# A change to a kernel

A Trainium2 kernel in Tile. Each change is traced through the code before it is run; then its result is given, and at the end why.

## The inputs

From the reference program:

~~~python
D_MODEL = 1024
BATCH = 1
SEQ = 256
DEPTH = 2
N_BRANCH = 4
MIX_W = D_MODEL // N_BRANCH
HEAD_DIM = 64
CONV_A_K = 31
NA_HEADS = MIX_W // HEAD_DIM
NA_ROWS = 8
NA_COLS = 16
GRID_W = 64
DIL_HEADS = MIX_W // HEAD_DIM
DIL_PAIRS = ((128, 1), (512, 4), (2048, 16))
SWA_Q_HEADS = MIX_W // HEAD_DIM
SWA_KV_HEADS = SWA_Q_HEADS // 2
SWA_WINDOW = 128
Q_BLOCK = 128
ROPE_THETA = 500000.0
ROPE_DIMS = HEAD_DIM // 4
D_FF = 2816
FFN_CONV_K = 3
EPS = 1e-6
NEG_INF = -1e30
IN_SIZES = (
    N_BRANCH * D_MODEL,
    2 * MIX_W,
    3 * NA_HEADS * HEAD_DIM,
    3 * DIL_HEADS * HEAD_DIM,
    SWA_Q_HEADS * HEAD_DIM,
    2 * SWA_KV_HEADS * HEAD_DIM,
)
N_IN = sum(IN_SIZES)
IN_SPLITS = [int(s) for s in np.cumsum(IN_SIZES)[:-1]]
CTX_LEN = 256
N_MOD = 9
D_MIX = 1024
F_GROUPS = 4
F_GROUP_DIM = 64
F_W = F_GROUPS * F_GROUP_DIM
CONV_HEADS = 4
CONV_HEAD_DIM = 64
CONV_W = CONV_HEADS * CONV_HEAD_DIM
CONV_K = 3
MLA_HEADS = 8
QK_NOPE = 64
QK_ROPE = 32
V_DIM = 64
OFF_F = 0
def setup_inputs(seed=0):
    out = dict(first_inputs(seed))
    for name, value in second_inputs(seed + 1).items():
        if name != "x":
            out[name + "_2"] = value
    return out
def setup_inputs(seed=0):
    import zlib
    import numpy as np
    out = dict(_drawn_inputs(seed))
    spreads = {}
    factors = {'g_mix': 3.826,
     'gate_b': 8.0,
     'a_conv_b': 5.487,
     'a_ln_g': 4.441,
     'a_ln_b': 8.0,
     'na_qn': 8.0,
     'na_kn': 8.0,
     'na_rpb': 3.624,
     'dil_qn': 8.0,
     'dil_kn': 8.0,
     'swa_qn': 8.0,
     'swa_kn': 8.0,
     'swa_sink': 8.0,
     'g_ffn': 2.687,
     'ffn_conv_b': 5.36,
     'ctx_2': 5.291,
     'ffn1_norm_2': 8.0,
     'mix_norm_2': 7.998,
     'q_norm_2': 64.0,
     'w_uq_2': 2.941,
     'kv_norm_2': 64.0,
     'ffn2_norm_2': 64.0,
     'final_norm_2': 8.162}
    for name, (base, spread) in spreads.items():
        noise = np.random.default_rng([zlib.crc32(name.encode()), seed]).standard_normal(out[name].shape)
        drawn = base * np.exp(spread * noise) if base else spread * noise
        out[name] = __import__('jax').numpy.asarray(drawn.astype(out[name].dtype))
    for name, factor in factors.items():
        out[name] = (out[name] * factor).astype(out[name].dtype)
    return out
~~~

## The kernel

This version passes the check below. Parts that the changes do not touch are left out, as marked.

~~~python
import math
from contextlib import ExitStack
import numpy as np
import concourse.bass as bass
import concourse.tile as tile
from concourse import mybir
from concourse.masks import make_identity
F32 = mybir.dt.float32
F32R = mybir.dt.float32r
BF16 = mybir.dt.bfloat16
AF = mybir.ActivationFunctionType
ALU = mybir.AluOpType
AX = mybir.AxisListType
P = 128
D = 1024
KD = 8
T = 256
DFF = 2816
KF = DFF // P
HF = KF // 2
LAYERS = 2
EPS = 1e-6
NEG = -1e30
ATT_SCALE = 96.0 ** -0.5
_C1 = {}
_C2 = {}
def _columns(table, widths):
    o = 0
    for name, n in widths:
        table[name] = (o, n)
        o += n
    return o
N1 = _columns(_C1, [
    ("fw", 132), ("fb", 44), ("gate_b", 32), ("cw", 62), ("cb", 2), ("lng", 2), ("lnb", 2), ("qkg", 11), ("sink", 4),
])
NF = 176
N2 = _columns(_C2, [
    ("n1", 8), ("nm", 8), ("n2", 8), ("fin", 8), ("qn", 3), ("kvn", 2), ("b_mod", 72), ("cw", 6),
])
def _cols(v):
    return v.reshape(-1, P).T
def _wtiles(w, cols):
    k, n = w.shape
    return w.reshape(k // P, P, n // cols, cols).transpose(2, 1, 0, 3)
def _qk_gain(g, rope):
    a = np.array(g, np.float32)
    if rope:
        a[:16] = 1.0
    return np.concatenate([a, a])
def host_arrays(inp):
    f = {k: np.asarray(v) for k, v in inp.items()}
    o = {}
    o["xT"] = f["x"][0].T.reshape(KD, P, T).transpose(1, 0, 2)
    o["cT"] = f["ctx_2"][0].T.reshape(KD, P, T).transpose(1, 0, 2)
    o["cond"] = np.stack([
        np.broadcast_to(f["c_2"][0], (P, D)), np.broadcast_to(f["c_ctx_2"], (P, D))], 1)
    sw = 6144 + np.concatenate([np.arange(64) + 64 * h for h in (0, 2, 1, 3)])
    w = f["w_in"]
    qkv = np.concatenate([w[:, :, 4608:6144], w[:, :, sw], w[:, :, 6400:6656]], 2)
    o["w1q"] = qkv.reshape(LAYERS, 4, 2, P, 4, 512).transpose(0, 4, 1, 3, 2, 5)
    a_in = w[:, :, 4096:4608].reshape(LAYERS, D, 2, 2, P).transpose(0, 1, 3, 2, 4).reshape(LAYERS, D, 512)
    o["w1a"] = np.stack([_wtiles(a_in[l], P) for l in range(LAYERS)])
    o["w1g"] = np.stack([_wtiles(w[l, :, :4096], P) for l in range(LAYERS)])
    o["w1b"] = f["w_branch"].reshape(LAYERS, 4, 2, P, 2, 512).transpose(0, 1, 4, 3, 2, 5)
    o["w1o"] = np.stack([_wtiles(f["w_out"][l], P) for l in range(LAYERS)])
    def ups(wu):
        pairs = wu.reshape(LAYERS, D, 2, KF, P).transpose(0, 1, 3, 2, 4).reshape(LAYERS, D, 2 * DFF)
        return np.stack([_wtiles(pairs[l], P) for l in range(LAYERS)])
    def downs(wd):
        return wd.reshape(LAYERS, 2, HF, P, KD, P).transpose(0, 1, 4, 3, 2, 5)
    o["w1u"] = ups(f["w_up"])
    o["w1d"] = downs(f["w_down"])
    o["w2u1"], o["w2d1"] = ups(f["ffn1_w_in_2"]), downs(f["ffn1_w_out_2"])
    o["w2u2"], o["w2d2"] = ups(f["ffn2_w_in_2"]), downs(f["ffn2_w_out_2"])
    o["wm"] = f["w_mod_2"].reshape(LAYERS, D, 72, P).transpose(0, 2, 3, 1)
    kr = 1664 + np.arange(32)
    krs = 1664 + (np.arange(32) ^ 8)
    order = np.concatenate([
        np.arange(1408, 1664), kr, kr, krs, krs, np.arange(1024, 1408), np.arange(0, 256),
        np.arange(512, 640), np.arange(768, 896), np.arange(640, 768), np.arange(896, 1024),
        np.arange(256, 512)])
    w2 = f["w_in_2"][:, :, order]
    o["w2i"] = np.stack([_wtiles(w2[l], P) for l in range(LAYERS)])
    uq = np.concatenate([
        np.concatenate([96 * h + np.arange(96), 96 * h + 64 + (np.arange(32) ^ 8)]) for h in range(8)])
    o["w2uq"] = f["w_uq_2"][:, :, uq].reshape(LAYERS, 3, P, 4, 256).transpose(0, 3, 2, 1, 4)
    ukv = np.concatenate([
        np.concatenate([128 * h + np.arange(64) for h in range(8)]),
        np.concatenate([128 * h + 64 + np.arange(64) for h in range(8)])])
    o["w2kv"] = f["w_ukv_2"][:, :, ukv].reshape(LAYERS, 2, P, 2, 512).transpose(0, 3, 2, 1, 4)
    o["w2o"] = np.stack([_wtiles(f["w_out_2"][l], P) for l in range(LAYERS)])
    p1 = np.zeros((LAYERS, P, N1), np.float32)
    p2 = np.zeros((LAYERS, P, N2), np.float32)
    def put(t, table, name, l, v):
        s, n = table[name]
        t[l, :, s:s + n] = v
    g16 = np.zeros((LAYERS, P, 2, 14, 16), np.float32)
    for l in range(LAYERS):
        put(p1, _C1, "gate_b", l, _cols(f["gate_b"][l].reshape(-1)))
        put(p1, _C1, "cw", l, _cols(f["a_conv_w"][l].reshape(-1)))
        put(p1, _C1, "cb", l, _cols(f["a_conv_b"][l]))
        put(p1, _C1, "lng", l, _cols(f["a_ln_g"][l]))
# ... lines 103 to 166 left out
class Net:
    def __init__(self, tc, ctx, aps, out):
        self.tc, self.nc, self.ctx, self.a, self.out = tc, tc.nc, ctx, aps, out
        pool = lambda name, bufs=1, **kw: ctx.enter_context(tc.tile_pool(name=name, bufs=bufs, **kw))
        self.const = pool("const")
        self.big = pool("big")
        self.psum = pool("psum", 8, space=bass.MemoryType.PSUM)
        self.mods = []
        self.hold = -1
        self.p_second = None
        self.nid = 0
        self.phase = ""
        self.gt = {}
    def nm(self, s):
        self.nid += 1
        return f"{self.phase}{s}{self.nid}"
    def t(self, tag, shape, bufs, dt=F32, pool=None):
        return (pool or self.big).tile(shape, dt, tag=tag, bufs=bufs, name=self.nm(tag))
    def ps(self, tag="ps", bufs=4):
        return self.psum.tile([P, 512], F32, tag=tag, bufs=bufs, name=self.nm(tag))
    def psc(self):
        return self.ps("sc", 2)
    def ptp(self):
        return self.ps("tp", 2)
    def f1(self):
        return self.t("f1", [P, 256], 4)
    def nq(self):
        return self.t("nq", [P, 256], 2)
    def f2(self):
        if self.p_second:
            return self.t("f2", [P, 512], 3, pool=self.p_second)
        return self.t("f2", [P, 512], 4, pool=self.p_first)
    def r4(self, *shape, more=False):
        if more:
            x = self.t("r4b", [P, 1028], 4, F32R, pool=self.p_second)
        else:
            x = self.t("r4", [P, 1028], 15, F32R)
        n = 1
        for v in shape:
            n *= v
        x = x[:, :n]
        if shape:
            names = "abcd"[:len(shape)]
            x = x.rearrange(f"p ({' '.join(names)}) -> p {' '.join(names)}",
                            **{n: s for n, s in zip(names[1:], shape[1:])})
        return x
    def raw(self, src):
        a, b = src.shape[1:]
        x = self.t("raw", [P, 1024], 4)[:, :a * b].rearrange("p (a b) -> p a b", a=a)
        self.nc.sync.dma_start(x, src)
        return x
    def weights(self, src, raw=None):
        a, b = src.shape[1:]
        x = self.raw(src) if raw is None else raw
        hi = self.t("whi", [P, 1024], 4, F32R)[:, :a * b].rearrange("p (a b) -> p a b", a=a)
        lo = self.t("wlo", [P, 1024], 4, F32R)[:, :a * b].rearrange("p (a b) -> p a b", a=a)
        if self.hold == 0:
            with self.tc.issue_after(self.root[0].ins), self.tc.issue_after(self.root[1].ins):
                self.split = self.parts(hi, lo, x)[1]
        else:
            self.split = self.parts(hi, lo, x)[1]
        self.hold -= 1
        return hi, lo
    def weights_half(self, src):
        x = self.raw(src)
        w = self.t("wm", [P, D], 2, F32R).rearrange("p (h a b) -> p h a b", h=2, a=4)
        self.parts(w[:, 0], w[:, 1], x)
        return w[:, 0], w[:, 1]
    def parts(self, hi, lo, src):
        act = self.nc.scalar.copy(hi, src)
        return act, self.nc.vector.tensor_tensor(lo, src, hi, ALU.subtract)
    def mm3(self, ps, L, R, st, sp):
        mm = self.nc.tensor.matmul
        mm(ps, L[0], R[0], start=st, stop=False)
        mm(ps, L[0], R[1], start=False, stop=False)
        mm(ps, L[1], R[0], start=False, stop=sp)
# ... lines 243 to 255 left out
    def norm_fin(self, st, w=256, f=1.0):
        nc = self.nc
        ps = self.ptp()[:, :w]
        nc.tensor.matmul(ps, self.ones, st["S"], start=True, stop=False)
        nc.tensor.matmul(ps, self.ones, st["q"], start=False, stop=True)
        return self.rsqrt(ps, w, f)
    def rsqrt(self, ps, w, f=1.0):
# ... lines 263 to 275 left out
    def setup(self):
        nc, c = self.nc, self.const
        self.ident = c.tile([P, P], F32, name="ident")
        make_identity(nc, self.ident)
        self.ones = c.tile([P, P], F32, name="ones")
        nc.vector.memset(self.ones, 1.0 / D)
        self.eps_sq = c.tile([P, 1], F32, name="eps_sq")
        nc.vector.memset(self.eps_sq, 1.0 / EPS ** 2)
        self.eps = c.tile([P, 1], F32, name="eps")
        nc.scalar.activation(self.eps, self.eps_sq, AF.Abs_reciprocal_sqrt)
        self.xs = c.tile([P, KD, T], F32, name="xs")
        gx = c.tile([P, 32], F32, name="gx")
# ... lines 288 to 290 left out
        for l in range(LAYERS):
            self.g["g_mix", l] = gx[:, 16 * l:16 * l + 8]
            self.g["g_ffn", l] = gx[:, 16 * l + 8:16 * l + 16]
        self.first = []
        self.gain = self.g["g_mix", 0]
        for i in range(4):
# ... lines 297 to 299 left out
            if i < 2:
                self.first.append(self.weights(self.a["w1q"][0, 0, i], raw))
            for d in (2 * i, 2 * i + 1):
                self.gained(d)
        for q in (2, 3):
            self.first.append(self.weights(self.a["w1q"][0, 0, q]))
        self.M = [[[c.tile([P, 24], F32, name=f"M{l}{s}{i}") for i in range(3)] for s in range(2)] for l in range(LAYERS)]
        self.A, self.B, self.G = {}, {}, {}
    def setup_later(self):
# ... lines 309 to 312 left out
        self.pf = c.tile([P, LAYERS, NF], F32, name="pf")
        nc.sync.dma_start(self.pf, p1[:, :, 0:NF])
        self.p2 = c.tile([P, LAYERS, N2], F32, name="p2")
        nc.sync.dma_start(self.p2, self.a["p2"].rearrange("l p n -> p l n"))
        self.cond = c.tile([P, 2, D], F32, name="cond")
# ... lines 318 to 335 left out
    def ctx_root(self):
        st = {}
        for i in range(2):
            x = self.raw(self.a["cT"][:, 4 * i:4 * i + 4, :])
            for j in range(4):
                self.norm_add(st, 4 * i + j, KD, x[:, j, :])
        self.Rc = self.t("Rc", [P, T], 1, pool=self.const)
        self.nc.vector.tensor_copy(self.Rc, self.norm_fin(st))
    def warm(self, after):
        x = self.t("warm", [P, 1], 2, pool=self.const)
        with self.tc.issue_after(after.ins):
            self.nc.scalar.activation(x, self.eps_sq, AF.Abs_reciprocal_sqrt)
        self.eps = x
    def c1(self, l, name, i, n=1):
        o = _C1[name][0] + i
        return self.pf[:, l, o:o + n] if o < NF else self.p1[:, l, o - NF:o - NF + n]
    def c2(self, l, name, i, n=1):
        o, _ = _C2[name]
        return self.p2[:, l, o + i:o + i + n]
    def queue_mods(self):
        for l in range(LAYERS):
            for step in range(3):
                for j in range(24):
                    for s in range(1 if l == 1 and 24 * step + j >= 40 else 2):
                        self.mods.append((l, step, j, s))
    def mod_step(self, n, upto=(LAYERS,)):
        nc = self.nc
        with self.tc.issue_after(self.split.ins):
            while n and self.mods and self.mods[0] < upto:
                n -= 1
                l, step, j, s = self.mods.pop(0)
                if s == 0:
                    self.wm = self.t("wm", [P, D], 2)
                    nc.sync.dma_start(self.wm, self.a["wm"][l, 24 * step + j])
                junk = self.t("junk", [P, D], 1, BF16)
                nc.vector.scalar_tensor_tensor(junk, self.wm, 1.0, self.cond[:, s, :], ALU.mult, ALU.mult,
                                               accum_out=self.M[l][s][step][:, j:j + 1])
    def mod_in(self, l, step):
# ... lines 374 to 376 left out
        for s in range(2):
# ... lines 378 to 380 left out
            M = self.M[l][s][step]
            nc.vector.tensor_tensor(self.BB[:, :, s], M[:, 0:8], self.c2(l, "b_mod", 24 * step, 8), ALU.add)
            A = self.t("MA", [P, 8], 4, pool=self.p_second)
# ... lines 384 to 386 left out
    def mod_out(self, l, step):
        nc = self.nc
        self.mod_step(999, (l, step, 24))
        for s in range(2):
            if s == 1 and l == 1 and step >= 1:
                continue
            G = self.t("MG", [P, 8], 4, pool=self.p_second)
            nc.vector.tensor_tensor(G, self.M[l][s][step][:, 16:24], self.c2(l, "b_mod", 24 * step + 16, 8), ALU.add)
            if step != 1:
                nc.vector.tensor_scalar(G, G, 0.5, None, ALU.mult)
            self.G[s] = G
    def h1(self, gain, R):
        nc = self.nc
        for k in range(KD):
            if k % 2 == 0:
                pair = self.r4(2, 2, T)
            f = self.f1()
            nc.vector.scalar_tensor_tensor(f, self.xs[:, k, :], gain[:, k:k + 1], R, ALU.mult, ALU.mult)
            self.parts(pair[:, k % 2, 0, :], pair[:, k % 2, 1, :], f)
            yield pair[:, k % 2, 0, :], pair[:, k % 2, 1, :]
    def add_x(self, st, d, ps, f=1.0):
        last = self.nc.vector.scalar_tensor_tensor(self.xs[:, d, :], ps, f, self.xs[:, d, :], ALU.mult, ALU.add)
        self.norm_add(st, d, KD, self.xs[:, d, :])
        if self.gain is not None:
            self.gained(d)
        return last
    def gained(self, d):
        if d == 0:
            self.pre = []
        if d % 2 == 0:
            self.pair = self.r4(2, 2, T)
        hi, lo = self.pair[:, d % 2, 0, :], self.pair[:, d % 2, 1, :]
        g = self.gain[:, d:d + 1]
        self.nc.scalar.activation(hi, self.xs[:, d, :], AF.Copy, scale=g)
        self.nc.vector.scalar_tensor_tensor(lo, self.xs[:, d, :], g, hi, ALU.mult, ALU.subtract)
        self.pre.append((hi, lo))
    def mix1(self, l, R):
        nc, a = self.nc, self.a
        big = self.p_first
# ... lines 426 to 429 left out
        def rope_tables():
            if l == 0:
                self.rope1 = self.t("rope1", [P, 2, 2, 16], 1, pool=big)
                nc.sync.dma_start(self.rope1, a["rope1"])
            g16 = self.f2()[:, :448].rearrange("p (a b c) -> p a b c", a=2, b=14)
            nc.sync.dma_start(g16, a["g16"][l])
            for tt in range(2):
                for cs in range(2):
                    nc.vector.tensor_tensor(rt[:, tt, cs], g16[:, cs],
                                            self.rope1[:, tt, cs, :].unsqueeze(1).to_broadcast([P, 14, 16]), ALU.mult)
        self.phase = "qkv"
        QK = [[self.t("gt", [P, 4 * T], 4, pool=big)[:, :n].rearrange("p (a b) -> p a b", b=64) for n in (1024, 384)]
              for _ in range(2)]
        V = [self.t("V1", [P, 2, 640], 2, F32R, pool=big) for _ in range(2)]
# ... lines 444 to 446 left out
        def headnorm(lo, n, rope):
# ... lines 448 to 456 left out
            for tt in range(2):
                x = QK[tt][lo // 16][:, lo % 16:lo % 16 + n, :]
                nc.vector.tensor_tensor(x, x, b[:, tt, :].unsqueeze(2).to_broadcast([P, n, 64]), ALU.mult)
                if rope:
# ... lines 461 to 465 left out
                    nc.vector.tensor_tensor(x[:, :, 0:16], t1, t2, ALU.add)
        pairs = [self.r4(2, 2, T) for _ in range(6)]
        qkT = {}
        def to_heads(i):
            self.phase = "tr"
            ps = self.ptp()[:, :T]
            for tt in range(2):
                x = QK[tt][i // 8][:, 2 * (i % 8):2 * (i % 8) + 2, :].rearrange("p a b -> p (a b)")
                nc.tensor.transpose(ps[:, tt * P:tt * P + P], x, self.ident)
            g = self.c1(l, "qkg", i)
            hi, lo = pairs[i // 2][:, i % 2, 0, :], pairs[i // 2][:, i % 2, 1, :]
            nc.scalar.activation(hi, ps, AF.Copy, scale=g)
            nc.vector.scalar_tensor_tensor(lo, ps, g, hi, ALU.mult, ALU.subtract)
            qkT[i] = (hi, lo)
        first = self.first
        pieces = self.h1(self.g["g_mix", l], R)
        h = []
        for c in range(4):
            self.phase = "qkv"
            first = first if c == 0 else []
            if c == 1:
                first = [self.weights(a["w1q"][l, 1, q]) for q in range(2)]
            ps = [self.ps() for _ in range(2)]
            for q in range(4):
                W = first[q] if q < len(first) else self.weights(a["w1q"][l, c, q])
                if (c, q) in ((1,0),(1,1),(1,2),(1,3),(2,0),(2,1),(2,2),(2,3)):
                    with self.tc.issue_after(self.split.ins):
                        h.append(next(pieces))
                for kk in range(2):
                    k = 2 * q + kk
                    for tt in range(2):
                        s = slice(tt * P, tt * P + P)
                        x = pre[k]
                        self.mm3(ps[tt], (x[0][:, s], x[1][:, s]), (W[0][:, kk, :], W[1][:, kk, :]),
                                 k == 0, k == KD - 1)
            for tt in range(2):
# ... lines 502 to 532 left out
        Y = {}
# ... lines 534 to 544 left out
        def work(k):
            if 0 <= k < len(heads):
                next(heads[k])
        def more():
            if fill:
                fill.pop(0)()
            if conv:
                with self.tc.issue_after(self.split.ins):
                    next(conv, None)
        for slot in range(len(heads) + 2):
            work(slot)
            more()
            work(slot - 1)
            more()
            work(slot - 2)
            more()
            if slot == 0:
                for i in (8, 10, 9):
# ... lines 563 to 570 left out
        for _ in conv:
# ... lines 572 to 590 left out
    def load_next(self):
        self.first = [self.weights(x) for x in self.next]
    def norm_end(self, st, cols=False):
        self.hold = 0
        R = self.norm_fin(st)
        if cols:
            root = self.root
            self.cols = self.token_root(st)
            self.root = root
        return R
    def token_root(self, st):
        nc = self.nc
        ps = self.ptp()[:, :2]
        for tt in range(2):
            c = slice(tt * P, tt * P + P)
            nc.tensor.matmul(ps[:, tt:tt + 1], st["S"][:, c], self.ones[:, 0:1], start=True, stop=False)
            nc.tensor.matmul(ps[:, tt:tt + 1], st["q"][:, c], self.ones[:, 0:1], start=False, stop=True)
        return self.rsqrt(ps, 2)
    def times(self, src, h, n=T, bank=None):
        W = src if isinstance(src, tuple) else self.weights(src)
        ps = (bank or self.ps)()[:, :n]
        for k in range(KD):
            self.mm3(ps, (W[0][:, k, :], W[1][:, k, :]), h[k], k == 0, k == KD - 1)
        return ps
    def conv_in(self, l, h, us):
        nc = self.nc
        pss = {}
        def unit(j, i):
            self.phase = "ci"
            pss[j, i] = self.times(self.a["w1a"][l, 2 * j + i], h)
            if i == 1:
                th = self.f1()
                nc.scalar.activation(th, pss[j, 1], AF.Tanh, scale=0.5)
                if j == 0:
                    us["both"] = self.t("rt", [P, 896], 1, pool=self.p_first)
                u = us["both"][:, j * (T + 30):(j + 1) * (T + 30)]
                nc.gpsimd.memset(u[:, 0:15], 0.0)
                nc.gpsimd.memset(u[:, T + 15:T + 30], 0.0)
                nc.vector.scalar_tensor_tensor(u[:, 15:T + 15], th, 1.0, pss[j, 0], ALU.add, ALU.mult)
                us[j] = u
        return [lambda i=i, j=j: unit(j, i) for j in range(2) for i in range(2)]
    def conv(self, l, us, Y):
# ... lines 633 to 647 left out
        ps = self.ptp()[:, :T]
        nc.tensor.matmul(ps, self.ones, y[0], start=True, stop=False)
        nc.tensor.matmul(ps, self.ones, y[1], start=False, stop=True)
# ... lines 651 to 653 left out
        for j in range(2):
            nc.vector.scalar_tensor_tensor(y[j], ps, -4.0, y[j], ALU.mult, ALU.add)
            q = self.f1()
            nc.scalar.activation(q, y[j], AF.Square)
            sq.append(q)
        ps = self.ptp()[:, :T]
        nc.tensor.matmul(ps, self.ones, sq[0], start=True, stop=False)
        nc.tensor.matmul(ps, self.ones, sq[1], start=False, stop=True)
        yield
        self.phase = "co"
        R = self.rsqrt(ps, T, 4.0)
# ... lines 665 to 670 left out
        for j in range(2):
# ... lines 672 to 677 left out
            nc.vector.scalar_tensor_tensor(lo, th, 0.5, hi, ALU.mult, ALU.subtract)
            out.append((hi, lo))
        Y[0] = out
    def heads1(self):
        yt = self.r4(2, 2, T)
        return [(yt[:, j, 0, :], yt[:, j, 1, :]) for j in range(2)], yt
    def attend1(self, l, kind, p, e, qkT, V, yt):
        nc = self.nc
        big = self.p_first
# ... lines 687 to 690 left out
        self.phase = kind
        ps = self.psc().rearrange("p (a b) -> p a b", a=2)
        for qt in range(2):
            s = slice(qt * P, qt * P + P)
            self.mm3(ps[:, qt, :], [x[rows, s] for x in qkT[q0 + p]], [x[rows, :] for x in qkT[kp]], True, True)
        s = self.t("sc1", [P, 512], 3, pool=big).rearrange("p (a b) -> p a b", a=2)
        if kind == "na":
# ... lines 698 to 725 left out
        PT = self.r4(2, 2, T)
# ... lines 727 to 729 left out
        py = self.ptp()[:, :T]
        for kt in range(2):
            self.mm3(py, (V[kt][:, 0, vp:vp + P], V[kt][:, 1, vp:vp + P]), (PT[:, 0, kt], PT[:, 1, kt]),
                     kt == 0, kt == 1)
        if kind == "swa":
# ... lines 735 to 739 left out
    def gates(self, l, n, h):
        nc = self.nc
        def unit(d):
            self.phase = f"g{n}"
            if d % 4 == 0:
                self.gt[n, d // 4] = self.t("gt", [P, 4 * T], 4, pool=self.p_first).rearrange("p (a b) -> p a b", a=4)
            ps = self.times(self.a["w1g"][l, 8 * n + d], h)
            nc.scalar.activation(self.gt[n, d // 4][:, d % 4, :], ps, AF.Tanh, scale=0.5,
                                 bias=self.g["hb", l][:, 8 * n + d:8 * n + d + 1])
        return [lambda d=d: unit(d) for d in range(KD)]
    def branch(self, l, n, Y, mixed):
        nc = self.nc
        W = {}
        def unit(c, j):
            self.phase = f"b{n}"
            if j == 0:
                W[c] = self.weights(self.a["w1b"][l, n, c])
            gt = self.gt[n, c][:, 2 * j:2 * j + 2, :]
            ps = self.ps().rearrange("p (a b) -> p a b", a=2)
            for i in range(2):
                o = (2 * j + i) * P
                for k in range(2):
                    self.mm3(ps[:, i, :], (W[c][0][:, k, o:o + P], W[c][1][:, k, o:o + P]), Y[n][k], k == 0, k == 1)
            m = mixed[c][:, 2 * j:2 * j + 2, :]
            if n == 1:
# ... lines 765 to 770 left out
    def ffn1(self, l, R):
# ... lines 772 to 774 left out
        self.gain = self.g["g_mix", 1] if l == 0 else None
        first = self.first_two(pre, (0,))
        W = self.weights(a["w1u"][l, 2])
        h = list(self.h1(self.g["g_ffn", l], R))
        self.phase = "up"
        g = []
        for j in range(KF):
# ... lines 782 to 784 left out
            for i in range(2):
                if j:
                    ps = self.times(W if 2 * j + i == 2 else a["w1u"][l, 2 * j + i], h)
                else:
                    ps = self.f1()
                    nc.vector.tensor_tensor(ps, first[i], R, ALU.mult)
                if l == 1 and j % 3 == 2 and i == 0:
                    self.mod_step(1, (0, 0, 16))
                c = KF * i + j
                u = self.f1()
                nc.scalar.activation(u, ps, AF.Identity, bias=self.c1(l, "fb", c), scale=self.c1(l, "fw", 44 + c))
                nc.vector.scalar_tensor_tensor(u[:, 1:T], ps[:, 0:T - 1], self.c1(l, "fw", c), u[:, 1:T],
                                               ALU.mult, ALU.add)
                nc.vector.scalar_tensor_tensor(u[:, 0:T - 1], ps[:, 1:T], self.c1(l, "fw", 88 + c), u[:, 0:T - 1],
                                               ALU.mult, ALU.add)
                us.append(u)
            s = self.f1()
            act = nc.scalar.activation(s, us[0], AF.Silu)
            if l == 0 and j == 8:
                with self.tc.issue_after(act.ins):
                    nc.scalar.activation(self.cond, self.cond, AF.Silu)
            nc.vector.tensor_tensor(s, s, us[1], ALU.mult)
            self.parts(pair[:, j % 2, 0, :], pair[:, j % 2, 1, :], s)
            g.append((pair[:, j % 2, 0, :], pair[:, j % 2, 1, :]))
        st = {}
        self.phase = "dn"
        for d in range(KD):
            if l == 1 and d == 5:
                self.mod_in(0, 0)
                self.h_c = [self.r4(2, 512, more=k >= 4) for k in range(KD)]
            ps = self.ps()[:, :T]
            for half in range(2):
                for k0, k1 in ((0, 6), (6, 11)):
                    W = self.weights(a["w1d"][l, half, d, :, k0:k1, :])
                    if k0 == 0 and (l == 0 or d < 4):
                        self.mod_step(1, (0, 0, 16))
                    if l == 1 and d in (5, 6):
                        k = 4 * (d - 5) + 2 * half + (k0 > 0)
                        with self.tc.issue_after(self.split.ins):
                            self.h2(1, self.Rc, self.h_c[k], k)
                    for k in range(k0, k1):
                        kk = half * HF + k
                        self.mm3(ps, (W[0][:, k - k0, :], W[1][:, k - k0, :]), g[kk], kk == 0, kk == KF - 1)
            if d == KD - 1:
                self.load_next()
            self.add_x(st, d, ps)
            if d == 5:
                self.warm(st["sq"])
        return self.norm_end(st, l == 0)
    def h2(self, s, R, x, k):
        nc = self.nc
        X = (self.xs, self.cs)[s]
        c = slice(s * T, s * T + T)
        f = self.f1()
        nc.vector.scalar_tensor_tensor(f, X[:, k, :], self.A[s][:, k:k + 1], R, ALU.mult, ALU.mult)
        b = self.B[s][:, k:k + 1]
        nc.scalar.activation(x[:, 0, c], f, AF.Identity, bias=b)
        nc.vector.scalar_tensor_tensor(x[:, 1, c], f, b, x[:, 0, c], ALU.add, ALU.subtract)
    def streams(self, Rs, ss, xs, third):
        for s in ss:
            for k in range(KD):
                if k == 5 and s == 0:
                    W = self.weights(third)
                self.h2(s, Rs[s], xs[k], k)
        return W
    def ahead(self, s, d, n4):
        nc = self.nc
        if d == 0 and s == 0:
            self.pre2 = []
        if s == 0:
            x = self.r4(1028, more=d >= n4)
            self.pre2.append([[x[:, o:o + n] for o in (b, b + n)] for b, n in ((0, T + 2), (516, T))])
            b = [y[:, T:T + 2] for y in self.pre2[d][0]]
            self.parts(b[0], b[1], self.BB[:, d, :])
        x = [y[:, 0:T] for y in self.pre2[d][s]]
        X = (self.xs, self.cs)[s][:, d, :]
        a = self.A[s][:, d:d + 1]
        nc.scalar.activation(x[0], X, AF.Copy, scale=a)
        nc.vector.scalar_tensor_tensor(x[1], X, a, x[0], ALU.mult, ALU.subtract)
    def firsts(self, ns, more=()):
        if ns == 1:
            out = []
            for W in self.first + list(more):
                W = W if isinstance(W, tuple) else self.weights(W)
                ps = (self.ps() if len(out) < 2 else self.psc())[:, 0:T + 2]
                for k in range(KD):
                    self.mm3(ps, (W[0][:, k, :], W[1][:, k, :]), self.pre2[k][0], k == 0, k == KD - 1)
                out.append(ps)
            return out
        pss = [self.ps() for _ in self.first]
        pc = self.ps() if ns == 2 else None
        out = []
        for s in range(ns):
            for i, w in enumerate(self.first):
                ps = pss[i][:, 0:T + 2] if s == 0 else pc[:, i * T:i * T + T]
                for k in range(KD):
                    self.mm3(ps, (w[0][:, k, :], w[1][:, k, :]), self.pre2[k][s], k == 0, k == KD - 1)
                out.append(ps)
        return out
    def rooted(self, outs, pss, Rs):
        nc = self.nc
        b = self.t("bs", [P, 4], 2, pool=self.p_second)
        for i in range(2):
            nc.vector.tensor_copy(b[:, 2 * i:2 * i + 2], pss[i][:, T:T + 2])
        for s, R in enumerate(Rs):
            for i in range(2):
                nc.vector.tensor_tensor(outs[i][:, s * T:s * T + T], pss[2 * s + i][:, 0:T], R, ALU.mult)
        return b
    def first_two(self, h, order):
        W = self.first
        pss = [self.ps() for _ in W]
        for s in order:
            c = slice(s * T, s * T + T)
            for k in range(KD):
                for w, ps in zip(W, pss):
                    self.mm3(ps[:, c], (w[0][:, k, :], w[1][:, k, :]), [x[:, c] for x in h[k]], k == 0, k == KD - 1)
        return [ps[:, :len(order) * T] for ps in pss]
    def gated_add(self, s, d, ps):
        X = (self.xs, self.cs)[s]
        return self.nc.vector.scalar_tensor_tensor(X[:, d, :], ps, self.G[s][:, d:d + 1], X[:, d, :],
                                                   ALU.mult, ALU.add)
    def ffn2(self, l, step, Rs, nh, ng, n4):
        nc, a = self.nc, self.a
        ns = len(Rs)
        N = ns * T
        wu, wd = ("w2u1", "w2d1") if step == 0 else ("w2u2", "w2d2")
        third = a[wu][l, 2]
        if l == 0 and step == 0:
            order, xs = (1, 0), self.h_c
            W = self.streams(Rs, (0,), xs, third)
            nu = 1
        else:
            order = None
            nu = 2 if ns == 1 else 1
            first = self.firsts(ns, [a[wu][l, i] for i in range(2, 2 * nu)])
            third = a[wu][l, 2 * nu]
            xs = [self.r4(2, 512, more=k >= nh) for k in range(KD)]
            W = self.streams(Rs, range(ns), xs, third)
        h = [(x[:, 0, :N], x[:, 1, :N]) for x in xs]
        X = (self.xs, self.cs)
        out = [{} for _ in range(ns)]
        Rs_in, Rs = Rs, []
        final = self.next is None
        rate = 2 if l == 0 and step == 0 else 1
        for half in range(2):
            g = []
            for jj in range(HF):
                j = half * HF + jj
                if j >= nu:
                    pss = []
                    for i in range(2):
                        pss.append(self.times(W if 2 * j + i == 2 * nu else a[wu][l, 2 * j + i], h, N))
                        self.mod_step(rate)
                elif order:
                    pss = self.first_two(h, order)
                s = self.f2()[:, :N]
                if j >= nu or order:
                    nc.scalar.activation(s, pss[0], AF.Silu)
                    nc.vector.tensor_tensor(s, s, pss[1], ALU.mult)
                else:
                    s2 = self.f2()[:, :N]
                    bs = self.rooted((s, s2), first[2 * j:] if ns == 1 else first, Rs_in)
                    for i in range(ns):
                        c = slice(i * T, i * T + T)
                        nc.scalar.activation(s[:, c], s[:, c], AF.Silu, bias=bs[:, i:i + 1])
                        nc.vector.scalar_tensor_tensor(s[:, c], s2[:, c], bs[:, 2 + i:3 + i], s[:, c],
                                                       ALU.add, ALU.mult)
                x = self.r4(2, 512, more=jj >= ng)
                self.parts(x[:, 0, :N], x[:, 1, :N], s)
                g.append((x[:, 0, :N], x[:, 1, :N]))
            if half == 0:
                self.mod_out(l, step)
            elif not final:
                self.mod_in(*((l, 1) if step == 0 else (1, 0)))
            for d in range(KD):
                ps = self.ps()[:, :N]
                Ws = []
                for k0, k1 in ((0, 6), (6, 11)):
                    Ws.append((k0, k1, self.weights(a[wd][l, half, d, :, k0:k1, :])))
                    if half == 0 or d < 5:
                        self.mod_step(1)
                if half == 1 and d == KD - 1 and self.next is not None:
                    self.load_next()
                for ss in ([[s] for s in range(ns)] if half == 1 and d == KD - 1 else [list(range(ns))]):
                    c = slice(ss[0] * T, (ss[-1] + 1) * T)
                    for k0, k1, W in Ws:
                        for k in range(k0, k1):
                            self.mm3(ps[:, c], (W[0][:, k - k0, :], W[1][:, k - k0, :]), [x[:, c] for x in g[k]],
                                     k == 0, k == HF - 1)
                    if final and half == 1 and d:
                        self.turn(d - 1)
                    for s in ss:
                        self.gated_add(s, d, ps[:, s * T:s * T + T])
                        if half == 1:
                            self.norm_add(out[s], d, KD, X[s][:, d, :])
                            if final:
                                continue
                            self.ahead(s, d, n4)
                            if d == KD - 1:
                                Rs.append(self.norm_end(out[s]))
                if half == 1 and d == 5:
                    self.warm(out[0]["sq"])
        if final:
            self.finish(out[0])
        return Rs
    def turn(self, d):
        nc = self.nc
        if d == 0:
            self.turned = [[self.ps() if hf else self.psc() for hf in range(2)] for _ in range(2)]
        f = self.f1()
        nc.scalar.activation(f, self.xs[:, d, :], AF.Copy, scale=self.g["fin", 0][:, d:d + 1])
        for tt in range(2):
            ps = self.turned[tt][d // 4]
            nc.tensor.transpose(ps[:, (d % 4) * P:(d % 4) * P + P], f[:, tt * P:tt * P + P], self.ident)
    def finish(self, st):
        nc = self.nc
        R = self.token_root(st)
        self.turn(KD - 1)
        for tt in range(2):
            r = R[:, tt:tt + 1]
            for i in range(2):
                o = self.t("raw", [P, 1024], 4)[:, :512]
                if i == 0:
                    nc.scalar.activation(o, self.turned[tt][0], AF.Copy, scale=r)
                else:
                    nc.vector.tensor_scalar(o, self.turned[tt][1], r, None, ALU.mult)
                nc.sync.dma_start(self.out[tt * P:tt * P + P, 512 * i:512 * i + 512], o)
    def lat_sq(self, pss, w):
        st = {}
        for i, ps in enumerate(pss):
            self.norm_add(st, i, len(pss), ps, w)
        return st
    def lat(self, st, pss, g, w):
        nc = self.nc
        n = len(pss)
        R = self.norm_fin(st, w, KD / n)
        out = []
        for i in range(n):
            f = self.f2()[:, :w]
            nc.vector.scalar_tensor_tensor(f, pss[i], g[:, i:i + 1], R, ALU.mult, ALU.mult)
            x = self.r4(2, 512)
            self.parts(x[:, 0, :w], x[:, 1, :w], f)
            out.append((x[:, 0, :w], x[:, 1, :w]))
        return out
    def mix2(self, l, Rs, nh, n4):
        nc, a = self.nc, self.a
        big = self.p_second
        qs = 2 if l == 0 else 1
        NQ = qs * T
        self.phase = "lat"
        pss = self.firsts(2)
        xs = [self.r4(2, 512, more=k >= nh) for k in range(KD)]
        W = self.streams(Rs, (0, 1), xs, a["w2i"][l, 2])
        h = [(x[:, 0, :], x[:, 1, :]) for x in xs]
        def proj(c, widths):
            return [self.times(a["w2i"][l, 2 * c + i], [[x[:, :n] for x in y] for y in h], n)
                    for i, n in enumerate(widths)]
        self.phase = "lat"
        pkv = self.t("r4", [P, 1028], 15)
        pkv = [pkv[:, 512 * i:512 * i + 512] for i in range(2)]
        bs = self.rooted(pkv, pss, Rs)
        for i in range(2):
            for s in range(2):
                x = pkv[i][:, s * T:s * T + T]
                nc.scalar.activation(x, x, AF.Identity, bias=bs[:, 2 * i + s:2 * i + s + 1])
        kst = self.lat_sq(pkv, 512)
        pk = self.times(W, h, 512)
        pq0 = self.times(a["w2i"][l, 3], [[x[:, :NQ] for x in y] for y in h], NQ)
        kvn = self.lat(kst, pkv, self.g["kvn", l], 512)
        k1, k2 = self.f2(), self.f2()
        nc.vector.tensor_tensor(k1[64:128, :], pk[0:64, :], self.rope2[0:64, 1, :], ALU.mult)
        nc.vector.tensor_tensor(k2[64:128, :], pk[64:128, :], self.rope2[64:128, 1, :], ALU.mult)
        nc.vector.tensor_tensor(k1[64:128, :], k1[64:128, :], k2[64:128, :], ALU.add)
        K = [self.t("K2", [P, 2, 512], 2, F32R, pool=big) for _ in range(2)]
        for x in K:
            nc.scalar.copy(x[64:128, 0, :], k1[64:128, :])
            nc.vector.tensor_tensor(x[64:128, 1, :], k1[64:128, :], x[64:128, 0, :], ALU.subtract)
        pq = [pq0] + [self.times(a["w2i"][l, 4 + i], [[x[:, :NQ] for x in y] for y in h], NQ, self.psc)
                      for i in range(2)]
        qst = self.lat_sq(pq, NQ)
        F = []
        for i, ps in enumerate(proj(3, (NQ, NQ))):
            x = self.r4(2, 512)
            self.parts(x[:, 0, :NQ], x[:, 1, :NQ], ps)
            F.append((x[:, 0, :], x[:, 1, :]))
        qn = self.lat(qst, pq, self.g["qn", l], NQ)
        self.phase = "cv"
        dd, dn = self.dft()
        us = []
        for j in range(2):
            pc, px = proj(4 + j, (NQ, NQ))
            cx = self.f2()[:, :NQ]
            nc.scalar.copy(cx, px)
            u = self.f2()[:, :NQ]
            nc.vector.tensor_tensor(u, pc, cx, ALU.mult)
            y = self.f2()[:, :NQ]
            w = lambda t: self.c2(l, "cw", 2 * t + j)
            nc.vector.tensor_scalar(y, u, w(1), None, ALU.mult)
            for s in range(qs):
                o = s * T
                nc.vector.scalar_tensor_tensor(y[:, o + 1:o + T], u[:, o:o + T - 1], w(0), y[:, o + 1:o + T],
                                               ALU.mult, ALU.add)
                nc.vector.scalar_tensor_tensor(y[:, o:o + T - 1], u[:, o + 1:o + T], w(2), y[:, o:o + T - 1],
                                               ALU.mult, ALU.add)
            us.append(y)
        cvs = []
        for j, ps in enumerate(proj(6, (NQ, NQ))):
            nc.vector.tensor_tensor(us[j], us[j], ps, ALU.mult)
            x = self.r4(2, 512)
            self.parts(x[:, 0, :NQ], x[:, 1, :NQ], us[j])
            cvs.append((x[:, 0, :NQ], x[:, 1, :NQ]))
        FO = self.fourier(F, qs, dd, dn)
        self.phase = "v"
        Wv = self.weights(a["w2kv"][l, 1])
        V = []
        for tt in range(4):
            ps = self.ps()
            c = slice(tt * P, tt * P + P)
            for k in range(2):
                self.mm3(ps, (kvn[k][0][:, c], kvn[k][1][:, c]), (Wv[0][:, k, :], Wv[1][:, k, :]), k == 0, k == 1)
            x = self.r4(2, 512)
            self.parts(x[:, 0], x[:, 1], ps)
            V.append(x)
        self.phase = "hd"
        att = [self.r4(2, 512, more=True) for _ in range(4)]
        Q = {}
        W = {}
        def head(hd):
            p, e = hd // 2, hd % 2
            if e == 0:
                W["k"] = self.weights(a["w2kv"][l, 0, :, :, p * P:p * P + P])
                W["q"] = self.weights(a["w2uq"][l, p])
                ps = self.ps()
                for k in range(2):
                    self.mm3(ps, (W["k"][0][:, k, :], W["k"][1][:, k, :]), kvn[k], k == 0, k == 1)
                W["p"] = ps
            x = K[e]
            self.parts(x[0:64, 0, :], x[0:64, 1, :], W["p"][64 * e:64 * e + 64, :])
            ps = self.ps()[:, :NQ]
            for k in range(3):
                c = slice(e * P, e * P + P)
                self.mm3(ps, (W["q"][0][:, k, c], W["q"][1][:, k, c]), qn[k], k == 0, k == 2)
            f = self.f2()[:, :NQ]
            nc.vector.tensor_tensor(f, ps, self.rope2[:, 0, :NQ], ALU.mult)
# ... lines 1129 to 1132 left out
        M = FO + cvs + [(x[:, 0, :NQ], x[:, 1, :NQ]) for x in att]
        X = (self.xs, self.cs)
        def fill(d):
            self.phase = "wa"
            if not 0 <= d < KD:
                return
            W = self.weights_half(a["w2o"][l, d, :, 0:4])
            ps = self.ps()[:, :NQ]
            for k in range(4):
                self.mm3(ps, (W[0][:, k, :], W[1][:, k, :]), M[k], k == 0, k == 3)
            for s in range(qs):
                self.gated_add(s, d, ps[:, s * T:s * T + T])
        gx = [self.attend2(0, h, Q, K, V, att) for h in range(8)]
        gc = [self.attend2(1, h, Q, K, V, att) for h in range(8)] if qs == 2 else []
        def step(g, k):
            if 0 <= k < len(g):
                next(g[k])
        for slot in range(8 + 3):
# ... lines 1151 to 1164 left out
        for d in range(KD):
            W = self.weights(a["w2o"][l, d, :, 4:8])
            if d < KD - 1:
                ps = self.ps()[:, :NQ]
                for k in range(4):
                    self.mm3(ps, (W[0][:, k, :], W[1][:, k, :]), M[4 + k], k == 0, k == 3)
                for s in range(qs):
                    self.gated_add(s, d, ps[:, s * T:s * T + T])
                    self.norm_add(st[s], d, KD, X[s][:, d, :])
                    self.ahead(s, d, n4)
            else:
                self.load_next()
                ps = self.ps()
                for s in range(qs):
                    c = slice(s * T, s * T + T)
                    for k in range(4):
                        self.mm3(ps[:, c], (W[0][:, k, :], W[1][:, k, :]), [x[:, c] for x in M[4 + k]], k == 0, k == 3)
                    self.gated_add(s, d, ps[:, c])
                    self.norm_add(st[s], d, KD, X[s][:, d, :])
                    self.ahead(s, d, n4)
                    Rs.append(self.norm_end(st[s]))
            if d == 5:
                self.warm(st[0]["sq"])
        return Rs
    def dft(self):
        dd = self.t("es", [P, 512], 3, F32R, pool=self.p_second).rearrange("p (a b) -> p a b", a=2)
        f = self.f1()
        self.nc.sync.dma_start(f, self.a["dft"][:, 0:256])
        self.parts(dd[:, 0], dd[:, 1], f)
        dn = [self.t("wm", [P, D], 2, F32R).rearrange("p (a b) -> p a b", a=2) for _ in range(2)]
        self.parts(dn[0], dn[1], self.raw(self.a["dft"][:, 256:1280].rearrange("p (a b) -> p a b", a=2)))
        return dd, dn
    def fourier(self, F, qs, dd, dn):
        Z = {}
        for s in range(qs):
            for tt in range(2):
                c = slice(s * T + tt * P, s * T + tt * P + P)
                ps = self.ps()
                for j in range(2):
                    self.mm3(ps[:, j * 256:j * 256 + 256], (F[j][0][:, c], F[j][1][:, c]),
                             (dd[:, 0], dd[:, 1]), True, True)
                z = self.r4(2, 512)
# ... lines 1207 to 1209 left out
        for j in range(2):
            ps = self.ps()[:, :qs * T]
            for s in range(qs):
                n = 0
                for tt in range(2):
                    for cs in range(2):
                        z = Z[s, tt]
                        c = slice(j * 256 + cs * P, j * 256 + cs * P + P)
                        r = slice(cs * 256, cs * 256 + 256)
                        self.mm3(ps[:, s * T:s * T + T], (z[:, 0, c], z[:, 1, c]), (dn[0][:, tt, r], dn[1][:, tt, r]),
                                 n == 0, n == 3)
                        n += 1
            x = self.r4(2, 512)
            self.parts(x[:, 0, :qs * T], x[:, 1, :qs * T], ps)
            out.append((x[:, 0, :qs * T], x[:, 1, :qs * T]))
        return out
    def attend2(self, s, hd, Q, Ks, V, att):
        nc = self.nc
        big = self.p_second
# ... lines 1229 to 1232 left out
        if s == 0:
            pss = [self.psc() for _ in range(2)]
        else:
            ps = self.psc()
            pss = [ps[:, 0:T], ps[:, T:]]
        for qt in range(2):
            c = slice(s * T + qt * P, s * T + qt * P + P)
            self.mm3(pss[qt], (q[:, 0, c], q[:, 1, c]), (K[:, 0, k0 * P:], K[:, 1, k0 * P:]), True, True)
        nm = self.t("nm2", [P, 2], 4, pool=big)
        sm = self.t("sm2", [P, 2], 4, pool=big)
        if s == 0:
            es = [self.t("es", [P, 512], 3, pool=big) for _ in range(2)]
            for qt in range(2):
                nc.vector.tensor_reduce(nm[:, qt:qt + 1], pss[qt], AX.X, ALU.max, negate=True)
        else:
            e2 = self.t("es", [P, 512], 3, pool=big)
            es = [e2[:, 0:T], e2[:, T:]]
            nc.vector.tensor_reduce(nm, ps.rearrange("p (a b) -> p a b", a=2), AX.X, ALU.max, negate=True)
        for qt in range(2):
            nc.scalar.activation(es[qt], pss[qt], AF.Exp, bias=nm[:, qt:qt + 1], accum_out=sm[:, qt:qt + 1])
        nc.vector.reciprocal(sm, sm)
        for qt in range(2):
# ... lines 1255 to 1259 left out
        if s == 0:
            PT = [self.t(n, [P, 1024], 4, F32R).rearrange("p (a b) -> p a b", a=4) for n in ("whi", "wlo")]
# ... lines 1262 to 1266 left out
        else:
            x = self.r4(2, 2, 256)
            PT = [x[:, 0], x[:, 1]]
# ... lines 1270 to 1275 left out
        py = self.ptp()[:, :T]
        c = slice(p * P, p * P + P)
        for kt in range(nk):
            v = V[k0 + kt]
            self.mm3(py, (v[:, 0, c], v[:, 1, c]), (PT[0][:, kt, :], PT[1][:, kt, :]), kt == 0, kt == nk - 1)
        rows = slice(64 * e, 64 * e + 64)
        o = slice(s * T, s * T + T)
        self.parts(att[p][rows, 0, o], att[p][rows, 1, o], py[rows, :])
        yield
    def run(self):
        self.body()
    def body(self):
# ... lines 1288 to 1290 left out
        with tc.tile_pool(name="first", bufs=1) as big:
# ... lines 1292 to 1297 left out
            R = self.norm_end(st, True)
            self.next = two("w1u", 0)
            R = self.mix1(0, R)
            self.next = q0(1)
            R = self.ffn1(0, R)
            self.next = two("w1u", 1)
            R = self.mix1(1, R)
        with tc.tile_pool(name="second", bufs=1) as big:
            self.p_second = big
            self.cs = big.tile([P, KD, T], F32, name="cs")
            nc.sync.dma_start(self.cs, a["cT"])
            self.rope2 = big.tile([P, 2, 512], F32, name="rope2")
            nc.sync.dma_start(self.rope2, a["rope2"])
            self.next = two("w2u1", 0)
            R = self.ffn1(1, R)
# ... lines 1313 to 1320 left out
def build(arrays):
    import concourse.bacc as bacc
    nc = bacc.Bacc("TRN2", target_bir_lowering=False, num_devices=1)
    aps = {}
    for name, v in arrays.items():
        aps[name] = nc.dram_tensor(f"in_{name}", v.shape, mybir.dt.from_np(v.dtype), kind="ExternalInput").ap()
    out = nc.dram_tensor("out_y", (T, D), F32, kind="ExternalOutput").ap()
    with tile.TileContext(nc) as tc, ExitStack() as ctx:
        Net(tc, ctx, aps, out).run()
    return nc
def kernel(**inputs):
    from concourse.bass_utils import run_bass_kernel_spmd
    arrays = host_arrays(inputs)
    nc = build(arrays)
    r = run_bass_kernel_spmd(nc, [{f"in_{k}": v for k, v in arrays.items()}], core_ids=[0])
    y = r.results[0]["out_y"]
    return y[None]
~~~

## The check

Each version is built for the chip and then run in the instruction-level simulator with its race detector on. The run must end, and the outputs must be finite and agree with the reference within bounds. A version can fail by a data race, a semaphore race, a deadlock, NaN or inf, wrong values, a read of memory that it has not written, or a refusal by the build. The simulator fills memory that was never written with NaN and refuses most reads of bytes that still belong to an earlier tile. Tile gives a tile its slot at its first write; tiles of one tag take their slots in the order in which the code first writes them, while other ready work may be reordered; a deadlock over slots is found when the kernel is built.

## Change 1, to the kernel above

~~~diff
--- before.py
+++ after.py
@@ -19,6 +19,7 @@
 KF = DFF // P
 HF = KF // 2
 LAYERS = 2
+NU = {(0, 2): 2, (1, 0): 2, (1, 2): 4}
 EPS = 1e-6
 NEG = -1e30
 ATT_SCALE = 96.0 ** -0.5
@@ -862,25 +863,20 @@
         nc.scalar.activation(x[0], X, AF.Copy, scale=a)
         nc.vector.scalar_tensor_tensor(x[1], X, a, x[0], ALU.mult, ALU.subtract)
     def firsts(self, ns, more=()):
-        if ns == 1:
-            out = []
-            for W in self.first + list(more):
-                W = W if isinstance(W, tuple) else self.weights(W)
-                ps = (self.ps() if len(out) < 2 else self.psc())[:, 0:T + 2]
+        Ws = self.first + list(more)
+        pairs = []
+        for j in range(len(Ws) // 2):
+            pss = [self.psc() if j % 2 else self.ps() for _ in range(2)]
+            pc = self.ps() if ns == 2 else None
+            pss = [x[:, 0:T + 2] for x in pss] + [pc[:, i * T:i * T + T] for i in range(2) if ns == 2]
+            pairs.append(pss)
+            W = [w if isinstance(w, tuple) else None for w in Ws[2 * j:2 * j + 2]]
+            for s, i in [(s, i) for s in range(ns) for i in range(2)] if j == 0 else [(s, i) for i in range(2) for s in range(ns)]:
+                if W[i] is None:
+                    W[i] = self.weights(Ws[2 * j + i])
                 for k in range(KD):
-                    self.mm3(ps, (W[0][:, k, :], W[1][:, k, :]), self.pre2[k][0], k == 0, k == KD - 1)
-                out.append(ps)
-            return out
-        pss = [self.ps() for _ in self.first]
-        pc = self.ps() if ns == 2 else None
-        out = []
-        for s in range(ns):
-            for i, w in enumerate(self.first):
-                ps = pss[i][:, 0:T + 2] if s == 0 else pc[:, i * T:i * T + T]
-                for k in range(KD):
-                    self.mm3(ps, (w[0][:, k, :], w[1][:, k, :]), self.pre2[k][s], k == 0, k == KD - 1)
-                out.append(ps)
-        return out
+                    self.mm3(pss[2 * s + i], (W[i][0][:, k, :], W[i][1][:, k, :]), self.pre2[k][s], k == 0, k == KD - 1)
+        return pairs
     def rooted(self, outs, pss, Rs):
         nc = self.nc
         b = self.t("bs", [P, 4], 2, pool=self.p_second)
@@ -915,7 +911,7 @@
             nu = 1
         else:
             order = None
-            nu = 2 if ns == 1 else 1
+            nu = NU[(l, step)]
             first = self.firsts(ns, [a[wu][l, i] for i in range(2, 2 * nu)])
             third = a[wu][l, 2 * nu]
             xs = [self.r4(2, 512, more=k >= nh) for k in range(KD)]
@@ -943,7 +939,7 @@
                     nc.vector.tensor_tensor(s, s, pss[1], ALU.mult)
                 else:
                     s2 = self.f2()[:, :N]
-                    bs = self.rooted((s, s2), first[2 * j:] if ns == 1 else first, Rs_in)
+                    bs = self.rooted((s, s2), first[j], Rs_in)
                     for i in range(ns):
                         c = slice(i * T, i * T + T)
                         nc.scalar.activation(s[:, c], s[:, c], AF.Silu, bias=bs[:, i:i + 1])
@@ -1032,7 +1028,7 @@
         qs = 2 if l == 0 else 1
         NQ = qs * T
         self.phase = "lat"
-        pss = self.firsts(2)
+        pss = self.firsts(2)[0]
         xs = [self.r4(2, 512, more=k >= nh) for k in range(KD)]
         W = self.streams(Rs, (0, 1), xs, a["w2i"][l, 2])
         h = [(x[:, 0, :], x[:, 1, :]) for x in xs]
~~~

### Trace

1. The hunks in order.
 - `NU = {(0, 2): 2, (1, 0): 2, (1, 2): 4}` is a new module table of counts.
 - `firsts` is rewritten to return a list of pairs. It touches PSUM tags `ps` (4 banks) and `sc` (2 banks), weight tags `raw`, `whi` and `wlo` (4 each), and reads `self.pre2`.
 - `nu = NU[(l, step)]` changes the number of early pairs, the index `third`, and the number of `mod_step` calls in half 0.
 - `rooted` now receives `first[j]`.
 - `mix2` takes `firsts(2)[0]`.

2. Python shape of `firsts`. `pc` is None when `ns == 1`; is it sliced? The filter `for i in range(2) if ns == 2` lets no element through, so it is not. The loop header is a conditional expression over two lists of `(s, i)`, which parses. `pss` for two streams is `[x0, x1, pc0, pc1]`, indexed `2 * s + i`: (0,0)→0, (0,1)→1, (1,0)→2, (1,1)→3. `rooted` reads `pss[2 * s + i]` and takes the bias columns from `pss[i][:, T:T + 2]`, so the layouts agree.

3. Who calls with which `ns`? `mix2` calls `firsts(2)` with no `more`, giving one pair; `[0]` yields the old four entries. `ffn2` at (0,0) takes the `order` branch and never reads `NU`. The remaining calls are in body lines left out. `step == 0` selects the first weights, and `mod_out` tests `step != 1`, so the other step is 2 by the code's numbering. `mix2` at layer 1 reads two streams, so (1,0) has two; it returns `qs = 1` root, so (1,2) has one.

4. Two streams, `nu = 2`. `more` holds pieces 2 and 3, so `Ws` has 4 entries. Pair 0 takes three `ps` banks (258, 258 and 2×256 columns). Pair 1 takes two `sc` banks and the fourth `ps` bank as `pc`. The total is exactly 4 `ps` and 2 `sc`. Does the root, computed just before, need one of these? `norm_fin` uses `ptp`, a separate tag, so it does not.

5. Two groups share each `pc` bank. For pair 0 the order is s0i0, s0i1, s1i0, s1i1. For pair 1 it is i0s0, i0s1, i1s0, i1s1. In both, the group in columns 0:256 has run all 24 matmuls before the group in 256:512 issues its `start=True`. The Trainium skill's PSUM page says such a start clears the written-bits over the bank and not the data, so the finished sum stays. The two groups are never open at once, and the start of each overwrites its own columns. This closes.

6. Weights, two streams. `self.first` holds W0 and W1; `W[i] = self.weights(Ws[2 * j + i])` makes W2 and W3, filling four `whi`/`wlo` slots once the last pieces before W0 and W1 (down pieces at (1,0), `w2o` pieces at (0,2)) are released. `third` (W4) needs W0, which pair 0's matmuls release; those depend only on `pre2`. With `hold == 0`, W2's split is the one issued after `self.root`. That root comes from `norm_end` of the last stream, before `firsts`, and needs no W2. No cycle.

7. One stream, `nu = 4`, at (1,2). `Ws` has 2 + 6 = 8 entries, four pairs. Pair 0 takes ps, ps; pair 1 sc, sc; pair 2 ps, ps; pair 3 sc, sc. Pair 3 therefore needs two `sc` banks while pair 1 holds both. Is this a slot deadlock? The banks come back when `rooted` has read pair 1 at `jj = 1`, which is written after `streams`. It must be checked that nothing on the way to that reading waits for pair 3.

8. Following that path: `rooted` for pair 1 needs `Rs_in` (computed earlier), `bs` number 1 (two slots, so bs0 and bs1 fit), and two `f2` tiles. The `f2` order is s0, s2_0, s1, s2_1, over three slots in `p_second`. s0, s2_0 and s1 take free ones. s2_1 needs one returned: s2_0 is last read by `nc.vector.scalar_tensor_tensor(s[:, c], s2[:, c], ...)` of pair 0, which needs only bs0, the Silu and s0. Slots come from a free pool, so s2_1 takes s2_0's. No `r4` tile is on this path, and neither is any `f1` or `whi` tile.

9. What about `r4`? `pre2` stays live until pair 3 has run, and the eight `xs` tiles of `streams`, then `x`, are first written in order behind it. The split `n4`, `nh`, `ng` is in lines left out. Even if some `xs` tile had to wait for a `pre2` tile, it would wait for pair 3, and pair 3 waits for its weights (step 10) and for step 8's readings, neither of which wants an `r4`. Vector and scalar work that is not ready does not stop ready `rooted` work from being scheduled. The dependency is one way.

10. Weights at (1,2): W6 and W7 take slots freed by W2 and W3 once pair 1's matmuls are done; `third` (W8) takes one freed by W4, pair 2. Pair 2 has the other two `ps` banks without any reading of pair 0. After that, pairs 2 and 3 are rooted at jj = 2 and 3; s0 by then needs `x` written, which needs an `r4` slot of `pre2`, which pair 3's completion allows. `turn` asks for `psc` only in half 1, after all pairs.

11. Indices of `third`: 4 for `nu = 2`, 8 for `nu = 4`. The use `W if 2 * j + i == 2 * nu` hits at j = nu, i = 0. All `nu` are below HF = 11, so `j < nu` happens only in half 0, and every piece is used once.

12. Fewer `mod_step` calls: is a modulation column read unwritten, or does a half-used `self.wm` cross `mix2`, where `dft` wants both `wm` slots? By the printed calls, layer 0 queues 144 entries, layer 1 queues 112. At (0,0): position 32 (if the left-out lines of `mod_in` flush to column 16), +40, +16, +44, +10 = 142 on entry to `mix2(0)`, unchanged and even. Then (0,2): 18 + 16 + 22 + 10 gives 208, that is 64 into layer 1 (66 before). `mod_in(1, 0)` needs 32 and has 54. At (1,0): 64 + 18 + 16 = 98, and 22 more in half 1 exceeds 112, so the queue is empty before `mix2(1)`. `mod_out` flushes anyway with `self.mod_step(999, (l, step, 24))`. No split pair crosses, though calls in the unseen `mix2` lines would shift the count by amounts the change does not alter.

13. Engines and values: the added matmuls use the same F32R operands, 258 or 256 columns within one bank. `pre2[k][0]` includes the two BB columns, so bias columns exist for each new pair. Mathematically a rooted pair equals a `times` pair on `h`. No instruction puts PSUM on GpSimd, and no SBUF tag or slot is added.

14. Weighing: the riskiest access is pair 3's first write into the `sc` banks still held by pair 1. It is closed by `bs = self.rooted((s, s2), first[j], Rs_in)`, whose reads of pair 1 depend on nothing behind pair 3, since s2_0 frees the fourth `f2` tile. The remaining doubt is the scheduler's handling of that inversion. The forecast is a pass.

Verdict before the run: it passes the check (chance of passing: 80 in 100).

### Result

The version passed the check.

## Why change 1 passed

A near version deadlocked:

~~~text
DeadlockException: Deadlock detected!
Tile wor44275_23978 (needed by I-23979, InstTensorCopy from kernel.py::237) is waiting for a slot of tag 'r4' of pool 'big' (bufs=15); all of that tag's slots are held by wor44157_23339, wor44163_23367, wor44169_23395, wor44175_23423, wor44181_23451, wor44187_23479, wor44194_23509, wor44206_23548, wor44253_23923, wor44254_23924, wor44255_23925, wor44256_23926, wor44257_23927, wor44258_23928, wor44259_23929.
Tile wof24281_23994 (needed by I-23999, InstTensorTensor from kernel.py::887) is waiting for a slot of tag 'f2' of pool 'second' (bufs=3); all of that tag's slots are held by wof24272_23969, wof24276_23981, wof24280_23993.
[cut]
~~~

From that version to this one:

~~~diff
--- before.py
+++ after.py
@@ -20,5 +20,5 @@
 HF = KF // 2
 LAYERS = 2
-NU = {(0, 2): 3, (1, 0): 3, (1, 2): 6}
+NU = {(0, 2): 2, (1, 0): 2, (1, 2): 4}
 EPS = 1e-6
 NEG = -1e30
~~~

The riskiest point is the one-stream call with `NU[(1, 2)]` at 4. `pss = [self.psc() if j % 2 else self.ps() for _ in range(2)]` gives pair 3 the two `sc` banks that pair 1 holds, and every `pre2` tile is read until pair 3 is done. Pair 1 must therefore be rooted first. That takes four `f2` tiles from three slots. s0 and s1 may stay held until their `x` is written, but s2_0 is released after pair 0's `scalar_tensor_tensor` into `s`, which does not wait for `x`, so s2_1 gets its slot.

The near version's 6 breaks this. Pair 5 needs the banks of pair 3, so pairs 2 and 3 must be rooted first. The message names `f2` tiles 4272, 4276 and 4280 as holders (s0, s1, s2 by the naming code) and 4281, pair 2's s2, as waiting. The `r4` tile 4275, pair 0's `x`, also waits: the 15 slots are held by eight tiles numbered 4157 to 4206, likely `pre2`, and seven `xs`, 4253 to 4259. `pre2` waits for pair 5, pair 5 for the `f2` slot that 4281 lacks, that slot for `x`, and `x` for `pre2`. The message is cut, so the PSUM link is read from the code. The numbering from 4253 to 4272 fits one stream, so 3 at two streams was not what the message shows.

On a chip. No chip run of this version is shown, and a pass in the simulator leaves that open.

The trace in hindsight. The forecast was right. Steps 7 and 8 decided it: pair 3 needs pair 1's `sc` banks, and s2_0 hands its `f2` slot to s2_1. Recounted: 32 + 40 + 16 + 44 + 10 = 142, then 208, then 98, as step 12 has it. Step 3 (callers), step 9 (the `n4`, `nh`, `ng` split) and step 12 (`mod_in` flush, calls in `mix2`) lean on left-out lines. The run settles step 14's doubt about the scheduler's handling of the inversion, for this build.

To carry over. When more PSUM pairs are computed ahead of a late operand, follow the pair that reuses a bank: the reading that frees it must fit in the scratch slots left while earlier results still wait for space that only the last pair releases.
